# Two-layer token mixer: chunked delta-rule recurrence, matrix-memory layer, gated FFNs

A Trainium2 kernel in Tile, and a series of changes to it. Each change is traced through the code, then its result is given.

Layer 0 builds per-channel-tile operands (`RB`, `LB`, `TT`, `vT`, `bv`) and `chains` then runs a chunked recurrence over 12 steps for two channel tiles, the lanes, in both time directions. A step has four stages: the state `S[k]` is projected into `qs`, `TT` turns that into `W`, `LT` and `W` form the next state, and products of `S[k]` and `W` are summed into `y2`. TensorE writes each product to a PSUM bank; VectorE and ScalarE move it to SBUF, and GpSimd scales the state. The pool `pp` has `bufs=1` and tags "0" to "7", each one 2 KiB bank wide, so tiles of one tag use it in turn. Tile orders accesses through slots and tracked dependencies, while `weave` interleaves the chain with operand preparation that uses other tags; layer 1 and the FFNs follow.

## The kernel

This version passes the check below. Parts that the changes do not touch are left out, as marked.

~~~python
import math
from contextlib import ExitStack, nullcontext
import numpy as np
import concourse.bass as bass
import concourse.tile as tile
from concourse import mybir
F32 = mybir.dt.float32
F32R = mybir.dt.float32r
AF = mybir.ActivationFunctionType
ALU = mybir.AluOpType
PSUM = bass.MemoryType.PSUM
DRAM = bass.MemoryType.DRAM
P = 128
D = 1024
KT = 8
T = 768
TC = 256
TL = 512
EPS = 1e-6
LN_EPS = 64e-5
NH = 22
EH = math.exp(-0.5)
class _Cols:
    def __init__(self):
        self.n = 0
        self.at = {}
    def add(self, name, k):
        self.at[name] = (self.n, k)
        self.n += k
PC = _Cols()
# ... lines 31 to 43 left out
PF = _Cols()
# ... lines 45 to 47 left out
PM = _Cols()
# ... lines 49 to 53 left out
CC = _Cols()
# ... lines 55 to 57 left out
def build(tc, *args, **kw):
    with ExitStack() as ctx:
        _build(ctx, tc, *args, **kw)
def _build(ctx, tc, xall, par, cst, ada_w, ada_t, w_in, w_out, ffn_up, ffn_down, lora, wsT, a_bs, c_in, c_gate, c_out, mneg, parf, parm, out):
    nc = tc.nc
    cp = ctx.enter_context(tc.tile_pool(name="const", bufs=1))
    dr = ctx.enter_context(tc.tile_pool(name="dram", bufs=1, space=DRAM))
    sm = ctx.enter_context(tc.tile_pool(name="small", bufs=1))
    pp = ctx.enter_context(tc.tile_pool(name="psum", bufs=1, space=PSUM))
    turn = {}
    def bank(name, role):
        turn[role] = turn.get(role, -1) + 1
        return pp.tile([P, 512], F32, tag=role[turn[role] % len(role)], name=name)
    par_s = cp.tile([P, PC.n], F32, name="par_s")
    nc.scalar.dma_start(par_s, par)
    cst_s = cp.tile([P, CC.n], F32, name="cst_s")
    nc.scalar.dma_start(cst_s, cst)
    def pc(name, i=0, n=1):
        o, k = PC.at[name]
        return par_s[:, o + i:o + i + n]
    def cc(name):
        o, k = CC.at[name]
        return cst_s[:, o:o + k]
    ident = cc("ident")
    eps_t = cp.tile([P, 4], F32, name="eps_t")
# ... lines 83 to 88 left out
    def load_raw(src, name, pool=None, w=1024):
        raw = (pool or strm.rawp).tile([P, 1024], F32, tag="raw", name=f"raw_{name}", bufs=strm.raw)[:, :w]
        nc.sync.dma_start(raw if len(src.shape) == 2 else raw.rearrange("p (a t) -> p a t", t=src.shape[-1]), src)
        return raw
    def load_w(src, name, pool=None, bufs=2, rawp=None, fine=False):
        raw = load_raw(src, name, rawp)
        pool, nh, nl = (pool, bufs, bufs) if pool else (strm.pool, strm.hi, strm.lo)
        hi = pool.tile([P, 1024], F32R, tag="hi", name=f"hi_{name}", bufs=nh)
        lo = pool.tile([P, 1024], F32R, tag="lo", name=f"lo_{name}", bufs=nl)
        for c in (slice(0, 1024),) if not fine else (slice(0, 512), slice(512, 1024)):
            nc.scalar.activation(hi[:, c], raw[:, c], AF.Copy)
            strm.sub.tensor_tensor(lo[:, c], raw[:, c], hi[:, c].bitcast(F32), ALU.subtract)
        return hi, lo
    def split(h, hi, lo):
        nc.vector.tensor_copy(hi, h)
        nc.vector.tensor_tensor(lo, h, hi.bitcast(F32), ALU.subtract)
    mm = nc.tensor.matmul
    V = nc.vector
    A = nc.scalar
    G = nc.gpsimd
    silu = cp.tile([P, KT, 32], F32, name="silu")
# ... lines 110 to 112 left out
    mod = [cp.tile([P, 2, 48], F32, name=f"mod{l}") for l in range(2)]
    def ada_gen(g, pool, tag, rawb, cols=1024, rtag="araw", width=None):
# ... lines 115 to 117 left out
        for kt in range(KT):
            for c0 in range(0, n, cols):
                pl = pool[(c0 // cols) % len(pool)] if isinstance(pool, list) else pool
                raw = pl.tile([P, width or cols], F32, tag=rtag, name=f"ada{g}{kt}{c0}", bufs=rawb)[:, :cols]
# ... lines 122 to 128 left out
        sb = (pool[0] if isinstance(pool, list) else pool).tile([P, width or 512], F32, tag=rtag, name=f"adasb_{g}", bufs=rawb)[:, :512]
# ... lines 130 to 138 left out
    srow = dr.tile([16, P], F32, name="srow")
    def silu_rows(role):
        t = sm.tile([P, 2, KT], F32, tag="srt", name="srt")
        V.tensor_copy(t, silu[:, :, 0:2].rearrange("p k c -> p c k"))
        pt = bank("srp", role)
        nc.tensor.transpose(pt[0:16, 0:P], t.rearrange("p c k -> p (c k)"), ident)
        r = sm.tile([16, P], F32, tag="ggr", name="srr")
        V.tensor_copy(r, pt[0:16, 0:P])
        nc.scalar.dma_start(srow, r)
    def ada_sums(rows, place):
# ... lines 149 to 152 left out
        for i in range(56):
            l, c = divmod(i + 40, 48)
            o = PC.at[f"ada_b{l}"][0] + c
            acc = sm.tile([P, 2, 2], F32, tag="aac", name=f"aac{i}", bufs=3)
# ... lines 157 to 166 left out
    def scale_vec(l, which):
        t = cp.tile([P, 2, 8], F32, name=f"gsc{l}{which}")
        nm = ("mix_pre", "ffn_pre")[which] + str(l)
        mi = (1, 4)[which]
        for cnd in range(2):
            nc.vector.scalar_tensor_tensor(t[:, cnd, :], mod[l][:, cnd, mi * 8:mi * 8 + 8], 1.0,
                                           pc(nm, 0, 8), ALU.add, ALU.mult)
        gsc[(l, which)] = t
    def rstd_of(a, b, name):
        r = sm.tile([P, 1], F32, tag="rstd", name=f"rstd_{name}", bufs=6)
        G.tensor_scalar(r, a, b, EPS, ALU.add, ALU.add)
        G.tensor_tensor(r, r, eps_t[:, 2:3], ALU.pow)
        return r
    def rstd_from(ss, name, inv_n, np_=P):
        r = sm.tile([P, 1], F32, tag="rstd", name=f"rstd_{name}", bufs=6)
        nc.gpsimd.tensor_scalar(r, ss, inv_n, EPS, ALU.mult, ALU.add)
        nc.gpsimd.tensor_tensor(r, r, eps_t[:, 2:3], ALU.pow)
        return r
    def norm_T(l, which, xt, hT, pool, scaled, t0, nt, cnd, role):
# ... lines 186 to 189 left out
        for i in range(t0, t0 + nt):
            q = []
            for hf in range(2):
                q.append(sm.tile([P, 1], F32, tag="sq", name=f"sn_{l}{which}{i}{hf}", bufs=12))
                j = pool.tile([P, 512], F32, tag="cv", name=f"nj_{l}{which}{i}{hf}", bufs=3)
# ... lines 195 to 201 left out
        for kt in range(KT):
# ... lines 203 to 205 left out
            h = pool.tile([P, 512], F32, tag="hf", name=f"hf_{l}{which}{t0}{kt}", bufs=2)
# ... lines 207 to 209 left out
    def proj_pass(unit, hT, name, role, g):
        wh = unit[0].rearrange("p (k c) -> p k c", k=KT)
        wl = unit[1].rearrange("p (k c) -> p k c", k=KT)
        p = bank(f"{'pc' if g else 'pl'}_{name}", role)[:, :(TL, TC)[g]]
        hh, hl = hT[2 * g:2 * g + 2]
        for kt in range(KT):
            mm(p, wh[:, kt, :], hh[:, kt], start=(kt == 0), stop=False)
            mm(p, wh[:, kt, :], hl[:, kt], start=False, stop=False)
            mm(p, wl[:, kt, :], hh[:, kt], start=False, stop=(kt == KT - 1))
        return p
    def proj_cm(unit, hT, name, role, ctx_too=True):
        return proj_pass(unit, hT, name, role, 0), proj_pass(unit, hT, name, role, 1) if ctx_too else None
    def h_tiles(pool, name, ctx_too=True):
        return [(pool[tg] if isinstance(pool, dict) else pool).tile([P, KT, w], F32R, tag=f"{tg}_{hl}", name=f"{name}_{tg}{hl}")
                for tg, w in (("lat", TL), ("ctx", TC))[:2 if ctx_too else 1] for hl in ("hi", "lo")]
    def conv3(dst, src, w0, w1, w2, n, bias=None):
        if bias is None:
            nc.scalar.activation(dst, src, AF.Copy, scale=w1)
        else:
            nc.scalar.activation(dst, src, AF.Identity, scale=w1, bias=bias)
        nc.vector.scalar_tensor_tensor(dst[:, 1:n], src[:, 0:n - 1], w0, dst[:, 1:n], ALU.mult, ALU.add)
        nc.vector.scalar_tensor_tensor(dst[:, 0:n - 1], src[:, 1:n], w2, dst[:, 0:n - 1], ALU.mult, ALU.add)
    mixd = dr.tile([8, P, T], F32, name="mixd")
    def woven(*gens):
        live = [[g[0], 0, g[1], g[2] if len(g) > 2 else 0.0] for g in gens]
        while live:
            k = min(range(len(live)), key=lambda j: live[j][3] + (1 - live[j][3]) * (live[j][1] + 0.5) / live[j][2])
            try:
                next(live[k][0])
                live[k][1] += 1
            except StopIteration:
                live.pop(k)
            yield
    def weave(*gens):
        for _ in woven(*gens):
            pass
    def part_of(g, n):
        for _ in range(n):
            next(g)
            yield
    def run(gen):
        for _ in gen:
            pass
    grow = [dr.tile([4, D], F32, name=f"grow{l}") for l in range(2)]
    def gate_rows(l, which, role):
        gg = sm.tile([P, 2, 8], F32, tag="gg", name=f"gg{l}{which}")
        m = (2, 5)[which] * 8
        nm = ("mix_post", "ffn_post")[which] + str(l)
        for cnd in range(2):
            V.tensor_tensor(gg[:, cnd], mod[l][:, cnd, m:m + 8], pc(nm, 0, 8), ALU.mult)
        pt = bank(f"ggt{l}{which}", role)
        nc.tensor.transpose(pt[0:16, 0:P], gg.rearrange("p a b -> p (a b)"), ident)
        gr = sm.tile([16, P], F32, tag="ggr", name=f"ggr{l}{which}")
        V.tensor_copy(gr, pt[0:16, 0:P])
        nc.sync.dma_start(grow[l][which * 2:which * 2 + 2].rearrange("r (k p) -> (r k) p", p=P), gr)
    with ExitStack() as lx:
        keep = lx.enter_context(tc.tile_pool(name="keep0", bufs=1))
        sgd = keep.tile([P, T], F32, name="sgd")
        tx = ExitStack()
        wkT = tx.enter_context(tc.tile_pool(name="inv0", bufs=1, side="right"))
        rx = ExitStack()
        wkR = rx.enter_context(tc.tile_pool(name="strm0", bufs=1, side="right"))
        hx = ExitStack()
        hp = hx.enter_context(tc.tile_pool(name="hT0", bufs=1, side="right"))
        hT = h_tiles(hp, "h0")
        strm.pool, strm.rawp, strm.sub = wkR, wkR, nc.gpsimd
        with ExitStack() as nx:
            npool = nx.enter_context(tc.tile_pool(name="nrm0", bufs=1))
            xt = [npool.tile([P, D], F32, tag="xt", name=f"x0_{i}", bufs=6) for i in range(6)]
# ... lines 279 to 284 left out
            xT = npool.tile([P, KT, T], F32, name="xT0")
            for (t0, nt, c0) in ((2, 4, 0), (0, 2, TL)):
                dgs = []
                for i in range(t0, t0 + nt):
                    ss = sm.tile([P, 1], F32, tag="ss", name=f"ss_00{i}", bufs=6)
                    j = npool.tile([P, D], F32, tag="nj", name=f"nj_00{i}")
# ... lines 291 to 313 left out
        wkS = lx.enter_context(tc.tile_pool(name="set3", bufs=1))
        ex = ExitStack()
        wkP = ex.enter_context(tc.tile_pool(name="prep0", bufs=1, side="right"))
        lw = wkP.tile([P, 1024], F32, name="lw")
        nc.scalar.dma_start(lw, lora[:, 0:1024])
        wsT_s = wkR.tile([P, 512], F32, name="wsT_s")
        scm = wkP.tile([P, T], F32, name="scm")
        G.memset(scm, 1.0)
        G.memset(scm.rearrange("p (c t) -> p c t", t=64)[:, :, 0:1], 0.0)
        hw0 = wkP.tile([P, 16], F32, name="hw0")
        V.tensor_scalar(hw0[:, 0:8], pc("w0", 0, 8), 0.5, None, ALU.mult)
        V.tensor_scalar(hw0[:, 8:16], pc("a0", 0, 8), 0.5, None, ALU.mult)
        hka = wkP.tile([P, 8], F32, name="hka")
# ... lines 327 to 331 left out
        twd = wkP.tile([P, T], F32, name="twd")
        adt = wkP.tile([P, T], F32, name="adt")
        prbank = lambda name: bank(name, "2435")
        def unit(col, name):
            return proj_cm(load_w(w_in[col], f"win{col}"), hT, name, "01")
        def lora_in(i, dst, fn, sc):
            pl, pcx = lps[i] if i < 2 else unit(20 + i, f"lora{i}")
            A.activation(dst[:, 0:TC], pcx, fn, scale=sc)
            A.activation(dst[:, TC:T], pl, fn, scale=sc)
        def conv_tile(col, pool, tag, name, bufs=1):
            pl, pcx = unit(col, name)
            y = pool.tile([P, T], F32, tag=tag, name=name, bufs=bufs)
            ci = col - 8
            for (a, n, src) in ((0, TC, pcx), (TC, TL, pl)):
                conv3(y[:, a:a + n], src, pc("shift0", ci), pc("shift1", ci), pc("shift2", ci), n)
            return y
        def bcast_mm(lhsT, rhs, name, bk):
            pb = bk(f"{name}b")
            mm(pb[:, :TC], lhsT, rhs[:, 0:TC], start=True, stop=True)
            pa = bk(f"{name}a")
            mm(pa, lhsT, rhs[:, TC:T], start=True, stop=True)
            return ((slice(0, TC), pb[:, :TC]), (slice(TC, T), pa))
        def rev(ap, d):
            return ap[:, ::-1] if d else ap
        st = {}
        setd = [dr.tile([P, 9216], F32, name=f"setd{ct}") for ct in range(3)]
        SET = (("RB", 3072), ("LB", 3072), ("TT", 1536), ("vT", T), ("bv", T))
        def set_tiles(pool, ct):
            return {k: pool.tile([P, n], F32, tag=k, name=f"{k}{ct}", bufs=1) for k, n in SET}
        def set_part(ct, k):
            o = 0
            for kk_, n in SET:
                if kk_ == k:
                    return setd[ct][:, o:o + n]
                o += n
        c3 = lambda t: t.rearrange("p (c t) -> p c t", t=64)
        def prep_e(ct, kT, rT):
            s = st[ct]
            W = lambda tag, name: wkP.tile([P, T], F32, tag=tag, name=f"{name}{ct}", bufs=TMP if tag == "tmp" else 1)
# ... lines 371 to 373 left out
            for sl, pb in bcast_mm(B64, sq, f"kkn{ct}", prbank):
                V.tensor_scalar(rn[:, sl], pb, 1e-12, None, ALU.max)
            A.activation(rn, rn, AF.Ln)
            A.activation(rn, rn, AF.Exp, scale=-0.5)
# ... lines 378 to 385 left out
            for d in range(2):
                n = f"{ct}_{d}"
                r0 = 64 * d
                def up(wofs, src, nm):
                    w = lw[r0:r0 + 64, wofs + ct * 128:wofs + ct * 128 + 128]
                    pb = prbank(f"{nm}b{n}")
                    mm(pb[:, :TC], w, src[r0:r0 + 64, 0:TC], start=True, stop=True)
                    pa = prbank(f"{nm}a{n}")
                    mm(pa, w, src[r0:r0 + 64, TC:T], start=True, stop=True)
                    return pa, pb[:, :TC]
                sl_l, sl_c = (slice(TC, T), slice(0, TC)) if d == 0 else (slice(0, TL), slice(TL, T))
# ... lines 397 to 409 left out
                Pe = wkP.tile([P, 12, 65], F32, tag="Pe", name=f"Pe{n}", bufs=2)
# ... lines 411 to 415 left out
                yield
                rb, lb = RBv[:, d * 12:d * 12 + 12], LBv[:, d * 12:d * 12 + 12]
                V.tensor_tensor(rb[:, :, 0, :], c3(rev(kk, d)), Pe[:, :, 0:64], ALU.mult)
                bt = W("tmp", f"bt{d}_")
                V.scalar_tensor_tensor(bt, a, 1.0, rev(kkh, d), ALU.add, ALU.mult)
                A.activation(a, a, AF.Identity, scale=hka[:, ct:ct + 1], bias=hka[:, 4 + ct:5 + ct])
                V.tensor_tensor(lb[:, :, 0, :], c3(bt), c3(Pi), ALU.mult)
                yield
                V.tensor_tensor(rb[:, :, 1, :], c3(rev(rT, d)), Pe[:, :, 1:65], ALU.mult)
                V.tensor_tensor(a, a, rev(kT, d), ALU.mult)
                V.tensor_tensor(lb[:, :, 1, :], c3(a), c3(Pi), ALU.mult)
# ... lines 427 to 438 left out
        def prep_n(ct):
# ... lines 440 to 442 left out
            NF = wkT.tile([P, 2, 32, 32], F32, tag="NF", name=f"NF{ct}")
            G.memset(NF[:, 0, 24:32, :], 0.0)
            for g8 in range(3):
                px, py = bank(f"nx{ct}{g8}", "23"), bank(f"ny{ct}{g8}", "45")
                for k in range(8):
                    u = g8 * 8 + k
                    mm(px[0:64, k * 64:k * 64 + 64], LBv[0:64, u, 0, :], RBv[0:64, u, 0, :], start=True, stop=True)
                    mm(py[64:128, k * 64:k * 64 + 64], LBv[64:128, u, 0, :], RBv[64:128, u, 0, :], start=True, stop=True)
                us = slice(g8 * 8, g8 * 8 + 8)
                for (pp, b0, e) in ((px, 0, A), (py, 64, V)):
                    p3 = pp.rearrange("p (u t) -> p u t", t=64)
                    cpy = e.copy if e is A else e.tensor_copy
# ... lines 455 to 463 left out
        def prep_t(ct, prbank):
            s = st[ct]
            NF = s["NF"]
            Ai = wkT.tile([P, 32, 32], F32, tag="Ai", name=f"Ai{ct}")
            V.transpose(Ai, NF[:, 0].rearrange("p u t -> p t u"))
            On = wkT.tile([P, 24, 32], F32, tag="On", name=f"On{ct}")
            V.transpose(On, NF[:, 1, 0:24])
            Ti = wkT.tile([P, 32, 32], F32, tag="Ti", name=f"Ti{ct}")
            G.memset(Ti, 0.0)
            G.memset(Ti.rearrange("p a b -> p (a b)")[:, 0:1024:33], 1.0)
            for s_ in range(31):
                m = 31 - s_
                for e, tag, c0, c1 in ((V, "fs", 0, min(s_ + 1, SPLIT)), (G, "fg", SPLIT, s_ + 1)):
# ... lines 477 to 479 left out
                    tp = wkT.tile([P, 272 if tag == "fs" else FGN], F32, tag=tag, name=f"{tag}{ct}{s_}")
# ... lines 481 to 486 left out
            Td = wkT.tile([P, 32, 32], F32, tag="Ai", name=f"Td{ct}")
            Tn = wkT.tile([P, 32, 32], F32, tag="Tn", name=f"Tn{ct}")
            V.transpose(Td, Ti)
            V.transpose(Tn, Ti.rearrange("p t s -> p s t"))
            s["TT"] = wkS.tile([P, 1536], F32, tag="TT", name=f"TT{ct}")
            TT = c3(s["TT"])
# ... lines 493 to 498 left out
            Wm = wkT.tile([P, 24, 32], F32, tag="Ai", name=f"Wm{ct}")
            for (u0, nu) in ((0, 16), (16, 8)):
                for b0 in (0, 64):
                    pw = prbank(f"w{ct}{u0}{b0}")
                    for k in range(nu):
                        mm(pw[b0:b0 + 32, k * 32:k * 32 + 32], On[b0 + 32:b0 + 64, u0 + k, :],
                           TT[b0 + 32:b0 + 64, u0 + k, 32:64], start=True, stop=True)
                    A.copy(Wm[b0:b0 + 32, u0:u0 + nu, :], pw[b0:b0 + 32, 0:nu * 32].rearrange("p (u t) -> p u t", t=32))
                yield
            for (u0, nu) in ((0, 16), (16, 8)):
                for b0 in (0, 64):
                    pw = prbank(f"t{ct}{u0}{b0}")
                    for k in range(nu):
                        mm(pw[b0:b0 + 32, k * 32:k * 32 + 32], Tn[b0:b0 + 32, :, u0 + k],
                           Wm[b0:b0 + 32, u0 + k, :], start=True, stop=True)
                    V.tensor_copy(TT[b0:b0 + 32, u0:u0 + nu, 32:64],
                                  pw[b0:b0 + 32, 0:nu * 32].rearrange("p (u t) -> p u t", t=32))
# ... lines 516 to 518 left out
        crit = lambda n: tc.high_priority(offset=n) if n else nullcontext()
        hsl = (slice(0, 64), slice(64, 128))
        def prep_g(ct, g):
            s = st[ct]
            n = f"{ct}{g}"
            rb, lb = s["rb"][g], s["lb"][g]
            AZ = ch.tile([P, 2, 8, 128], F32, tag="AZ", name=f"AZ{n}", bufs=4)
            for d in range(2):
                xs = [bank(f"az{n}{d}{h}", "01") for h in range(2)]
                for j in range(4):
                    for h in range(2):
                        mm(xs[h][:, j * 128:j * 128 + 128], lb(d, j)[hsl[h]], rb(d, j)[hsl[h]], start=True, stop=True)
                for h in range(2):
                    V.tensor_tensor(AZ[:, h, 4 * d:4 * d + 4], xs[h].rearrange("p (u t) -> p u t", t=128),
                                    maskA.unsqueeze(1).to_broadcast([P, 4, 128]), ALU.mult)
                yield
            LT = ch.tile([P, 8, 128], F32, tag="LT", name=f"LT{n}", bufs=4)
            W = ch.tile([P, 8, 2, 64], F32, tag="W", name=f"W{n}", bufs=4)
            Q0 = ch.tile([P, 8, 64], F32, tag="Q0", name=f"Q0{n}", bufs=4)
            for d in range(2):
                x = bank(f"lt{n}{d}", "01")
                for j in range(4):
                    nc.tensor.transpose(x[:, j * 128:j * 128 + 128], lb(d, j), ident)
                A.copy(LT[:, 4 * d:4 * d + 4], x.rearrange("p (u t) -> p u t", t=128))
                x = bank(f"vt{n}{d}", "01")
                for j in range(4):
                    c = (4 * g + j + 8 * d) % 12 * 64
                    nc.tensor.transpose(x[:, j * 128:j * 128 + 128], s["vp"][d][:, c:c + 128], ident)
                A.copy(W[64:128, 4 * d:4 * d + 4], x[64:128].rearrange("p (u h t) -> p u h t", h=2, t=64))
                yield
            x = bank(f"q0{n}", "01")
            for k in range(8):
                for h in range(2):
                    mm(x[hsl[h], k * 64:k * 64 + 64], AZ[64:128, h, k, 0:64], W[64:128, k, h], start=True, stop=True)
            A.copy(Q0, x.rearrange("p (u t) -> p u t", t=64))
            s["g"][g] = AZ, LT, W, Q0
            yield
        def chains(cts, y2):
            dh = [(d, h) for d in range(2) for h in range(2)]
            S = [None, None]
            for i in range(12):
                g, j = divmod(i, 4)
                us = (i, 12 + (8 + i) % 12)
                cks = (i, 11 - (8 + i) % 12)
                lane = []
                for k, ct in enumerate(cts):
                    s = st[ct]
                    n = f"{ct}_{i}"
                    lane.append((k, s, n, *s["g"][g], bank(f"c{n}", "24"[k]), bank(f"y{n}", "56"[k])))
                lo, hi = min(cks), max(cks)
                rv = lambda ap, d: ap[:, ::-1] if d else ap
                reg = lambda b, q: b[:, q * 128:q * 128 + 128].rearrange("p (d t) -> p d t", d=2)
                out = lambda b, q, d, h, r=None: b[hsl[h if r is None else r], q * 128 + d * 64:q * 128 + d * 64 + 64]
                w2 = lambda tag, k, n, bufs=1: ch.tile([P, 2, 64], F32, tag=f"{tag}{k}", name=f"{tag}{n}", bufs=bufs)
                qs, sp = [None, None], [None, None]
                for k, s, n, AZ, LT, W, Q0, pb, py in lane:
                    with crit(CR):
                        if i:
                            for d, h in dh:
                                mm(out(pb, 0, d, h), s["rb"][g](d, j)[hsl[h], 0:64], S[k][hsl[h], d], start=True, stop=True)
                            qs[k] = w2("Qs", k, n)
                            V.tensor_tensor(qs[k], reg(pb, 0), Q0[:, j:8:4], ALU.add)
                            for d, h in dh:
                                mm(out(py, 0, int(cks[d] == hi), h), S[k][hsl[h], d], rv(s["rb"][g](d, j)[hsl[h], 64:128], d),
                                   start=not d, stop=False, skip_group_check=True)
# ... lines 584 to 587 left out
                for k, s, n, AZ, LT, W, Q0, pb, py in lane:
                    pe = bank(f"e{n}", "3")
                    with crit(CR):
                        for d, h in dh:
                            mm(out((pb, pe)[h], 1, d, 0), s["tt"][g](d, j)[hsl[h]],
                               qs[k][hsl[h], d] if i else Q0[hsl[h], 4 * d + j], start=True, stop=True)
                        A.copy(W[0:64, j:8:4, 0], reg(pb, 1)[0:64])
                        V.tensor_copy(W[0:64, j:8:4, 1], reg(pe, 1)[0:64])
                yield
                Sn = [None, None]
                for k, s, n, AZ, LT, W, Q0, pb, py in lane:
                    if i < 11:
                        with crit(CR):
                            for d, h in dh:
                                mm(out(pb, 2, d, h), LT[:, 4 * d + j, h * 64:h * 64 + 64], W[:, 4 * d + j, h], start=True, stop=True)
                            Sn[k] = w2("S", k, n, 2)
                            for d in range(2):
                                pl = s["PL"][:, us[d]:us[d] + 1]
                                if i:
                                    V.scalar_tensor_tensor(Sn[k][:, d], reg(pb, 2)[:, d], pl, sp[k][:, d], ALU.mult, ALU.add)
                                else:
                                    V.tensor_scalar(Sn[k][:, d], reg(pb, 2)[:, d], pl, None, ALU.mult)
                yield
                first = i < 2 or 4 <= i < 8
                for k, s, n, AZ, LT, W, Q0, pb, py in lane:
                    for d, h in dh:
                        mm(out(py, 0, int(cks[d] == hi), h), W[:, 4 * d + j, h], rv(AZ[:, h, 4 * d + j, 64:128], d),
                           start=not i, stop=True, skip_group_check=True)
                    yv = c3(y2[:, k])[:, lo:hi + 1:hi - lo]
                    if first:
                        A.copy(yv, reg(py, 0))
                    else:
                        V.tensor_tensor(yv, reg(py, 0), yv, ALU.add)
                S = Sn
                yield
        def finish(cts, y2, roles):
            cbank = [lambda name, r=r: bank(name, r) for r in roles]
            parts = (slice(0, TC), slice(TC, T))
            work = []
            for k, ct in enumerate(cts):
                y, yc = y2[:, k], late["p"].tile([P, T], F32, tag="ep", name=f"yc{ct}", bufs=2)
                work.append((ct, yc, y, cbank[k]))
                for sl, pb in bcast_mm(cc("Cen"), y, f"cen{ct}", cbank[k]):
                    V.tensor_copy(yc[:, sl], pb)
# ... lines 632 to 649 left out
        def sgu(g):
            role = "7" if g == 3 else "67"
            pl, pcx = unit(g, f"u{g}")
            ug = wkR.tile([P, T], F32, tag="ug", name=f"ug{g}", bufs=1)
# ... lines 654 to 657 left out
            vg = wkR.tile([P, T], F32, tag="vg", name=f"vg{g}", bufs=1)
            A.activation(vg[:, 0:TC], pcx, AF.Gelu_apprx_tanh)
            A.activation(vg[:, TC:T], pl, AF.Gelu_apprx_tanh)
            bsb = wkR.tile([P, P], F32, tag="bsb", name=f"bsb{g}")
            nc.sync.dma_start(bsb, a_bs[:, g * 128:g * 128 + 128].to_broadcast([P, P]))
            yield
            for (t0, nt) in ((0, 2), (2, 4)):
                pt = bank(f"vt{g}{t0}", role)
                for i in range(nt):
                    tk = t0 + i
                    nc.tensor.transpose(pt[:, i * 128:i * 128 + 128], vg[:, tk * 128:tk * 128 + 128], ident)
                vns = []
                for i in range(nt):
                    tk = t0 + i
                    ss = sm.tile([P, 1], F32, tag="ss", name=f"sgss{g}{tk}", bufs=6)
                    vn = wkR.tile([P, P], F32, tag="vn", name=f"vn{g}{tk}", bufs=5)
                    A.activation(vn, pt[:, i * 128:i * 128 + 128], AF.Square, accum_out=ss)
                    r = rstd_from(ss, f"sg{g}{tk}", 1.0 / 128)
                    V.tensor_scalar(vn, pt[:, i * 128:i * 128 + 128], r, None, ALU.mult)
                    vns.append(vn)
                pz = bank(f"pz{g}{t0}", role)
                for i in range(nt):
                    mm(pz[:, i * 128:i * 128 + 128], vns[i], wsT_s[:, g * 128:g * 128 + 128], start=True, stop=True)
                w = nt * 128
                o = vg[:, t0 * 128:t0 * 128 + w]
# ... lines 683 to 690 left out
        def ada_job(jobs, pool, rawb, *how):
            for g in jobs:
                yield from ada_gen(g, pool, "7", rawb, *how)
        def kr(ct):
            st[ct] = {}
            for c0, tag in ((12, "kT"), (8, "rT")):
                st[ct][tag] = conv_tile(c0 + ct, wkP, tag, f"{tag}{ct}", 2)
                yield
        def v(ct):
            st[ct]["vT"] = conv_tile(16 + ct, wkS, "vT", f"vT{ct}")
            yield
        def chained(*gens):
            for g in gens:
                yield from g
        def start_prep(ct):
            PLt = keep.tile([P, 24], F32, name=f"PL{ct}")
            st[ct]["PL"] = PLt
            for k, n in SET:
                if k not in ("vT", "TT"):
                    st[ct][k] = wkS.tile([P, n], F32, tag=k, name=f"{k}{ct}")
            return prep_e(ct, st[ct]["kT"], st[ct]["rT"])
        TMP = 5
        SPLIT, FGN = 32, 1
# ... lines 714 to 718 left out
        SG = chained(*[sgu(g) for g in range(4)])
        def part(n):
            for _ in range(n):
                next(SG)
                yield
        NA = (4, 6, 6)
# ... lines 725 to 734 left out
        rx.close()
        T3 = prep_t(3, lambda name: bank(name, "7"))
        ch = lx.enter_context(tc.tile_pool(name="chain0", bufs=1))
        nc.sync.dma_start(set_part(2, "TT"), st[2]["TT"])
        CR = 60
        def load_v(ct):
            vp = [ch.tile([P, 64 + T], F32, tag=f"vp{d}", name=f"vp{ct}{d}", bufs=2) for d in range(2)]
            for d in range(2):
                G.memset(vp[d][:, 0:64], 0.0)
            if ct < 3:
                nc.sync.dma_start(vp[0][:, 64:], set_part(ct, "vT"))
            else:
                G.tensor_copy(vp[0][:, 64:], st[3]["vT"])
            G.tensor_copy(vp[1][:, 64:], vp[0][:, 64:][:, ::-1])
            st[ct]["vp"] = vp
        def load_g(ct, g):
            s = st[ct]
            for k, key, w in (("lb", "LB", 128), ("rb", "RB", 128), ("tt", "TT", 64)):
                if ct == 3:
                    f = lambda d, j, key=key, w=w: s[key].rearrange("p (u t) -> p u t", t=w)[:, (4 * g if d == 0 else 12 + (8 + 4 * g) % 12) + j]
                else:
                    t = ch.tile([P, 2, 4, w], F32, tag=key, name=f"{key}{ct}{g}", bufs=LBN if key == "LB" else 4)
# ... lines 757 to 762 left out
        def load_bv(ct):
            t = late["p"].tile([P, T], F32, tag="bv", name=f"bvr{ct}", bufs=2)
            nc.sync.dma_start(t, set_part(ct, "bv"))
            st[ct]["bv"] = t
        LBN = 2
        late = {}
        def inverse():
            yield from T3
            tx.close()
            late["p"] = lx.enter_context(tc.tile_pool(name="late0", bufs=1))
            late["lwg"] = late["p"].tile([P, 512], F32, name="lwg")
            nc.scalar.dma_start(late["lwg"], lora[:, 1024:1536])
        def preps(cts, g):
            for ct in cts:
                if g == 0:
                    load_v(ct)
                load_g(ct, g)
            for ct in cts:
                yield from prep_g(ct, g)
        ys = [ch.tile([P, 2, T], F32, name="y01")]
        pairs = ((0, 1), (2, 3))
        C = [chains(pairs[0], ys[0])]
# ... lines 785 to 787 left out
        for b, (k, g) in enumerate(blocks):
            todo = [(part_of(C[k], 16), 16)]
            if b < 5:
                kk_, gg_ = blocks[b + 1]
                todo.append((preps(pairs[kk_], gg_), 10))
            if b == 0:
                todo.append((inverse(), 13))
            elif b < 3:
                todo.append((part_of(ada, 8), 8))
            elif b == 3:
                for ct in range(2):
                    load_bv(ct)
                F01 = finish((0, 1), ys[0], ("7", "7"))
                todo.append((part_of(F01, 5), 5))
            elif b == 4:
                todo.append((F01, 6))
            weave(*todo)
            if b == 2:
                ys.append(late["p"].tile([P, 2, T], F32, name="y23"))
                C.append(chains(pairs[1], ys[1]))
                run(ada)
                gate_rows(0, 0, "7")
# ... lines 810 to 813 left out
    def gate_bcast(l, which, cnd, pool, name):
        gb = gbp.tile([P, D], F32, tag="gb", name=f"gb_{name}")
        r = which * 2 + cnd
        nc.sync.dma_start(gb, grow[l][r:r + 1, :].to_broadcast([P, D]))
        return gb
    def post(o, gb, xin, xout, pool, name, dst=None):
        sq = []
        for hf in range(2):
            q = sm.tile([P, 1], F32, tag="sq", name=f"sq_{name}{hf}", bufs=12)
            j = pool.tile([P, 512], F32, tag="cv", name=f"jk_{name}{hf}", bufs=3)
# ... lines 824 to 826 left out
        for hf in range(2):
            sl = slice(hf * 512, hf * 512 + 512)
            t = pool.tile([P, 512], F32, tag="cv", name=f"pt_{name}{hf}", bufs=3)
# ... lines 830 to 835 left out
        def step(i, k, w, lh, halves=(0, 1)):
            for hf in halves:
                c = slice(hf * 512, hf * 512 + 512)
                f, e = k == kord[0], k == kord[-1]
                j = tiles.index(i)
                hi, lo = lh[0][:, j * 128:j * 128 + 128], lh[1][:, j * 128:j * 128 + 128]
                mm(o[i][hf], hi, w[0][:, c], start=f, stop=False)
                mm(o[i][hf], hi, w[1][:, c], start=False, stop=False)
                mm(o[i][hf], lo, w[0][:, c], start=False, stop=e)
# ... lines 845 to 855 left out
    def ffn(l, xt, hT, ctx_too, after, final=None, beneath=None):
        with ExitStack() as fx:
            hidp = fx.enter_context(tc.tile_pool(name=f"fhid{l}", bufs=1))
            hid = [hidp.tile([P, NH, w], F32, tag=f"hid{g}", name=f"hid{l}{g}") for g, w in ((0, TL), (1, TC))[:2 if ctx_too else 1]]
            fpar = hidp.tile([P, PF.n], F32, name=f"fpar{l}")
            nc.scalar.dma_start(fpar, parf[l])
            sp = fx.enter_context(tc.tile_pool(name=f"fs{l}", bufs=1))
            fill = beneath(sp) if beneath else None
            for j in range(NH):
# ... lines 865 to 874 left out
                cv = sp.tile([P, TL], F32, tag="cv", name=f"cv{l}{j}", bufs=3)
# ... lines 876 to 890 left out
                if ctx_too:
                    cvc = sp.tile([P, TC], F32, tag="cvc", name=f"cvc{l}{j}", bufs=2)
# ... lines 893 to 898 left out
            def group(cnd):
# ... lines 900 to 902 left out
                def lhs(k):
                    hi = sp.tile([P, 512], F32R, tag="hhi", name=f"hhi{l}{cnd}{k}", bufs=3)[:, :w]
                    lo = sp.tile([P, 512], F32R, tag="hlo", name=f"hlo{l}{cnd}{k}", bufs=3)[:, :w]
                    A.activation(hi, hid[cnd][:, k], AF.Copy)
                    V.tensor_tensor(lo, hid[cnd][:, k], hi.bitcast(F32), ALU.subtract)
                    return hi, lo
                def done(i, o):
                    post(o, gb, xt[i], xt[i], sp, f"f{l}{i}", final[(i - 2) * 128:(i - 1) * 128] if l else None)
# ... lines 911 to 919 left out
            if ctx_too:
                g = group(1)
                run(part_of(g, 6))
                xs = hidp.tile([P, 4, D], F32, tag="hid0", name="xs_lat")
                after(sp, 0, lambda i: xs[:, i - 2])
                run(g)
                xc = hidp.tile([P, 2, D], F32, tag="hid1", name="xs_ctx")
                after(sp, 1, lambda i: xc[:, i])
    strm.sub, strm.hi, strm.lo = nc.vector, 3, 3
    xp = ctx.enter_context(tc.tile_pool(name="x", bufs=1))
    H = {tg: ctx.enter_context(tc.tile_pool(name=f"H{tg}", bufs=1, side="right")) for tg in ("lat", "ctx")}
    xcx = ExitStack()
    xcp = ctx.enter_context(tc.tile_pool(name="xc", bufs=1))
    xt = [(xcp if i < 2 else xp).tile([P, D], F32, name=f"x{i}") for i in range(6)]
    strm.pool = ctx.enter_context(tc.tile_pool(name="strm", bufs=1))
    gbp = ctx.enter_context(tc.tile_pool(name="gatebc", bufs=1))
    strm.rawp = ctx.enter_context(tc.tile_pool(name="strmr", bufs=1))
    with ExitStack() as ox:
        wrp = ox.enter_context(tc.tile_pool(name="worw", bufs=1))
        wp = [ox.enter_context(tc.tile_pool(name=f"wo{k}", bufs=1)) for k in range(KT)]
        op = ox.enter_context(tc.tile_pool(name="op0", bufs=1))
# ... lines 941 to 952 left out
        def group(tiles, cnd, role):
            gb = gate_bcast(0, 0, cnd, op, f"o0{cnd}")
            def done(i, o):
                xin = op.tile([P, D], F32, tag="xin", name=f"xin{i}", bufs=2)
                nc.sync.dma_start(xin, xall[i])
                post(o, gb, xin, xt[i], op, f"o0{i}")
            return down(tiles, role, kord, lambda k: W[k], lambda k: [aT[2 * cnd + e][:, k] for e in range(2)],
                        f"o0{cnd}", 2, done)
# ... lines 961 to 964 left out
        wspare = lambda n, i: wp[n // 2].tile([P, D], F32, tag=("hi", "lo")[n % 2], name=f"xs0{i}")
# ... lines 966 to 968 left out
    xd = dr.tile([4, P, D], F32, name="xd")
    hT1 = []
    def to_layer1(pool, cnd, spare):
        if cnd == 0:
            hT1.extend(h_tiles(H, "h1"))
            norm_T(1, 0, xt, hT1, pool, spare, 2, 4, 0, "1357")
            for i in range(2, 6):
                nc.sync.dma_start(xd[i - 2], xt[i])
        else:
            norm_T(1, 0, xt, hT1, pool, spare, 0, 2, 1, "1357")
    def beneath(pool):
        def rows(q):
            return pool.tile([P, 512], F32, tag=("hhi", "hf")[q // 2], name=f"srb{q}", bufs=3 - q // 2)
        def place(name, kind):
            return pool.tile([P, 512], F32, tag=("hhi", "hlo")[kind == "raw"], name=name, bufs=3)
        return ada_sums(rows, place)
# ... lines 985 to 987 left out
    with ExitStack() as ox:
        with ExitStack() as lx:
            pk = lx.enter_context(tc.tile_pool(name="pers1", bufs=1))
            wk = lx.enter_context(tc.tile_pool(name="wk1", bufs=1))
            mpar = pk.tile([P, PM.n], F32, name="mpar")
            nc.scalar.dma_start(mpar, parm)
            def pm(name, i=0, n=1):
                o = PM.at[name][0]
                return mpar[:, o + i:o + i + n]
            R = 64
            csb = pk.tile([P, 8, 6], F32, name="csb")
            colt = pk.tile([P, 18, R], F32, name="colt")
            nmd = dr.tile([R, TL], F32, name="nmd")
            csd = dr.tile([R, 6], F32, name="csd")
            gx = ExitStack()
            rw = gx.enter_context(tc.tile_pool(name="rows", bufs=1, side="right"))
            cols = {}
            def gates():
                rn = rw.tile([R, 4, T], F32, name="rn")
# ... lines 1007 to 1009 left out
                RT = lambda name: rw.tile([R, T], F32, tag=name, name=name)
# ... lines 1011 to 1033 left out
                ms = rw.tile([R, 7], F32, name="ms")
# ... lines 1035 to 1041 left out
                def nat(dst, fn):
                    for d in range(2):
                        q = slice(32 * d, 32 * d + 32)
                        for (a, b) in ((0, TC), (TC, T)):
                            o = dst(q, a, b)
                            if o is not None:
                                fn(o[:, ::-1] if d else o, q, slice(a, b))
# ... lines 1049 to 1051 left out
                t1 = rw.tile([R, T], F32, tag="li", name="t1")
                t2 = rw.tile([R, T], F32, tag="lf", name="t2")
# ... lines 1054 to 1065 left out
                cs = rw.tile([R, 6], F32, name="cs")
# ... lines 1067 to 1083 left out
            cnh = wk.tile([P, 8], F32, name="cnh")
            V.tensor_scalar(cnh, pm("c_norm", 0, 8), 0.5, None, ALU.mult)
            skq = wk.tile([P, 8], F32, name="skq")
            V.tensor_scalar(skq, pm("c_skip", 0, 8), 0.25, None, ALU.mult)
            msk = wk.tile([P, 2, P], F32, name="msk")
# ... lines 1089 to 1091 left out
            def front(h):
                xcs, zs = [], []
                zt = (xp.tile([P, D], F32, tag="x2", name=f"z{h}") if h % 2 else
                      xcp.tile([P, D], F32, tag="x0", name=f"z{h}")).rearrange("p (k t) -> p k t", k=2)
                for k2 in range(2):
# ... lines 1097 to 1099 left out
                    xm = (xp.tile([P, T], F32, tag="x5", name=f"xm{ct}") if k2 else
                          wk.tile([P, T], F32, tag="xm", name=f"xm{ct}"))
                    cv = wk.tile([P, T], F32, tag="cv1", name=f"cv1{ct}")
# ... lines 1103 to 1105 left out
                    xc = (xp.tile([P, T], F32, tag=f"x{3 + k2}", name=f"xc{ct}") if h % 2 else
                          wk.tile([P, T], F32, tag="xc", name=f"xc{ct}", bufs=2))
# ... lines 1108 to 1120 left out
            def qkv(h):
                qT = xcp.tile([P, D], F32, tag="x1", name=f"qT{h}").rearrange("p (k t) -> p k t", k=2)
                kT = wk.tile([P, 2, TL], F32, tag="kT", name=f"kTc{h}")
                kt_ = [wk.tile([P, 6, 256], F32R, tag=f"ktok{e}", name=f"ktok{e}{h}") for e in range(2)]
                vt = wk.tile([P, 6, 258], F32, tag="vtok", name=f"vtok{h}")
                G.memset(vt[:, :, 256:258], 1.0)
                for k2 in range(2):
# ... lines 1128 to 1130 left out
                    for w in range(3):
                        b = wk.tile([P, 32, 4], F32, tag="bd", name=f"bd{ct}{w}", bufs=3)
# ... lines 1133 to 1157 left out
            def back(h):
                qT, kT, kt_, vt = qk[h]
                nmt = gbp.tile([P, D], F32, tag="gb", name=f"nmt{h}").rearrange("p (d t) -> p d t", d=2)
                for d in range(2):
                    nc.sync.dma_start(nmt[:, d], nmd[32 * d + h:32 * d + h + 1, :].to_broadcast([P, TL]))
                St = wk.tile([P, 4, P], F32, tag="St", name=f"St{h}")
# ... lines 1164 to 1169 left out
                hs = [wk.tile([P, 256], F32, tag="hsum", name=f"hs{h}{n}", bufs=4) for n in range(4)]
                seen = set()
                C = [None, None]
                for i in range(6):
                    for d in range(2):
                        n = i if d == 0 else (1 - i if i < 2 else 7 - i)
                        nm = f"{h}{i}{d}"
                        if n >= 2:
                            m = n - 2
                            Dm = wk.tile([P, P], F32, tag="Dm", name=f"Dm{nm}", bufs=2)
# ... lines 1180 to 1186 left out
                            it = wk.tile([P, 258], F32, tag="it", name=f"it{nm}", bufs=2)
# ... lines 1188 to 1191 left out
                            dn = sm.tile([P, 1], F32, tag="dn", name=f"dn{nm}", bufs=4)
# ... lines 1193 to 1200 left out
                        if i < 5:
                            vw = [wk.tile([P, 258], F32R, tag=f"vw{e}", name=f"vw{e}{nm}", bufs=2) for e in range(2)]
                            A.activation(vw[0], vt[:, n], AF.Copy, scale=col(3, n, d, h))
                            V.scalar_tensor_tensor(vw[1], vt[:, n], col(3, n, d, h), vw[0].bitcast(F32), ALU.mult, ALU.subtract)
                            Cn = C[d] or wk.tile([P, 2, 258], F32, tag=f"C{d}", name=f"C{nm}", bufs=1)
# ... lines 1206 to 1217 left out
            def head_out(h):
                hs, (xcs, zs) = hs4[h], hd[h]
                for m in range(4):
                    q = sm.tile([P, 1], F32, tag="ss", name=f"hq{h}{m}", bufs=6)
                    it = wk.tile([P, 258], F32, tag="it", name=f"hj{h}{m}", bufs=2)
# ... lines 1223 to 1238 left out
            op = ox.enter_context(tc.tile_pool(name="act1", bufs=1, side="right"))
            ah = op.tile([P, KT, TL], F32R, name="ah1")
            al = op.tile([P, KT, TL], F32R, name="al1")
# ... lines 1242 to 1249 left out
        with tc.tile_pool(name="op1", bufs=1) as op2:
            gb = gate_bcast(1, 0, 0, op2, "o1")
            def done(i, o):
                xin = op2.tile([P, D], F32, tag="xin", name=f"xin1{i}", bufs=4)
                nc.sync.dma_start(xin, xd[i - 2])
                xt[i] = xp.tile([P, D], F32, tag=f"x{i}", name=f"xb{i}")
                post(o, gb, xin, xt[i], op2, f"o1{i}")
# ... lines 1257 to 1259 left out
            norm_T(1, 1, xt, hT, op2, lambda i: op2.tile([P, D], F32, tag="xin", name=f"xs1{i}", bufs=4), 2, 4, 0, "02461357")
# ... lines 1261 to 1264 left out
    def put(name, v, cols=PC, dst=par):
        o, k = cols.at[name]
        dst[:, o:o + k] = np.ascontiguousarray(v.reshape(k, P).T)
# ... lines 1268 to 1298 left out
    def putc(name, v):
        o, k = CC.at[name]
        cst[:, o:o + k] = v
# ... lines 1302 to 1334 left out
def kernel(**inputs):
# ... lines 1336 to 1340 left out
    for name, a in packed.items():
        a = np.ascontiguousarray(a)
        arrays[f"in_{name}_dram"] = a
        args.append(nc.dram_tensor(f"in_{name}_dram", a.shape, mybir.dt.from_np(a.dtype), kind="ExternalInput").ap())
    out = nc.dram_tensor("out_0_dram", (TL, D), F32, kind="ExternalOutput").ap()
# ... lines 1346 to 1350 left out
~~~

## The check

Each version is built for the chip and then run in the instruction-level simulator with its race detector on. The run must end, and the outputs must be finite and agree with the reference within bounds. A version can fail by a data race (a PSUM bank conflict among them), a semaphore race, a deadlock, NaN or inf, wrong values, a read of memory that it has not written, or a refusal by the build. The simulator fills memory that was never written with NaN and refuses most reads of bytes that still belong to an earlier tile. Tile gives a tile its slot at its first write; tiles of one tag take their slots in the order in which the code first writes them, while other ready work may be reordered; a deadlock over slots is found when the kernel is built.

## Change 1, to the kernel above

~~~diff
--- before.py
+++ after.py
@@ -578,9 +578,6 @@
                                 mm(out(pb, 0, d, h), s["rb"][g](d, j)[hsl[h], 0:64], S[k][hsl[h], d], start=True, stop=True)
                             qs[k] = w2("Qs", k, n)
                             V.tensor_tensor(qs[k], reg(pb, 0), Q0[:, j:8:4], ALU.add)
-                            for d, h in dh:
-                                mm(out(py, 0, int(cks[d] == hi), h), S[k][hsl[h], d], rv(s["rb"][g](d, j)[hsl[h], 64:128], d),
-                                   start=not d, stop=False, skip_group_check=True)
                         if 0 < i < 11:
                             sp[k] = w2("SP", k, n)
                             G.tensor_tensor(sp[k], S[k], s["PL"][:, us[0]:us[1] + 1:us[1] - us[0]].unsqueeze(2).to_broadcast([P, 2, 64]), ALU.mult)
~~~

The four matmuls per lane that put the product of `S[k]` and the right half of `s["rb"]` into `py` when `i` is nonzero are removed. Two things are to be checked: whether `y2` still receives every term it needs for `i` > 0, and whether the remaining `py` matmuls with `start=not i` meet written-bits in the state they rely on.

Before the diff, `py` collects two products for `i` > 0: `S[k]` with the right half of `s["rb"]`, and `W` with `AZ`. Afterwards only the second remains, so `y2` lacks the state term in 11 of 12 steps. That is a fault of values, which shows only when the outputs are compared at the end.

At `i` = 0 the four remaining matmuls run with `start` true, `d` = 0 before `d` = 1. Here `cks` is (0, 3), so `d` = 0 writes columns 0-63 and `d` = 1 columns 64-127. The Trainium skill, "PSUM — Partial Sum Buffer", states that a start clears the written-bits of the whole bank in the quadrants written. After `d` = 1, only columns 64-127 have bits set.

At `i` = 1 `cks` is (1, 2), so the columns are the same, and `start=not i` is false. Lane 0's new tile has the same bank, tag "5", which no other matmul of `chains` touches. Its `d` = 1 matmuls find set bits and add onto the step 0 tile's bytes. This read is refused in step 1, long before any comparison; a chip would add the stale sums.

Verdict: it reads memory that it has not written, or goes out of bounds.

Result: the version read memory that it had not written, or went out of bounds.

~~~text
RuntimeError: Attempt to read data for psum tensor y0_1_3723 (id: 209) accessed memory that's potentially conflicting with
  - y0_0_3580 (line 70, 
~~~

## Change 2, to the kernel above

~~~diff
--- before.py
+++ after.py
@@ -609,10 +609,16 @@
                                     V.tensor_scalar(Sn[k][:, d], reg(pb, 2)[:, d], pl, None, ALU.mult)
                 yield
                 first = i < 2 or 4 <= i < 8
-                for k, s, n, AZ, LT, W, Q0, pb, py in lane:
-                    for d, h in dh:
-                        mm(out(py, 0, int(cks[d] == hi), h), W[:, 4 * d + j, h], rv(AZ[:, h, 4 * d + j, 64:128], d),
-                           start=not i, stop=True, skip_group_check=True)
+                lo, hi = min(cks), max(cks)
+                for k, s, n, AZ, LT, W, Q0, pb, pe in lane:
+                    py = bank(f"y{n}", "6")
+                    for d in range(2):
+                        rv = lambda ap: ap[:, ::-1] if d else ap
+                        for h in range(2):
+                            o = out(py, 0, int(cks[d] == hi), h)
+                            mm(o, W[:, 4 * d + j, h], rv(AZ[:, h, 4 * d + j, 64:128]), start=True, stop=not i)
+                            if i:
+                                mm(o, S[k][hsl[h], d], rv(s["rb"][g](d, j)[hsl[h], 64:128]), start=False, stop=True)
                     yv = c3(y2[:, k])[:, lo:hi + 1:hi - lo]
                     if first:
                         A.copy(yv, reg(py, 0))
~~~

The last loop takes a new `py` from bank "6" and forms the `W` and `S[k]` products there as one group per `d` and `h`, while the earlier `py` matmuls stay. Two things are to be checked: whether old and new `py` tiles can take tag "6" in turn, and whether each `start=True` in `py` leaves the other groups' sums intact.

For `i` > 0 the first writes in tag "6" come in this order: lane 1's old tile in the first loop, lane 0's new `py`, lane 1's new `py`. The old tile has only its four matmuls as accessors and is free when they finish. Lane 0's new tile is read into `yv` by code that stands before lane 1's first write. Each tile waits only for earlier code, so one slot suffices. The old tiles are never read.

In the new `py`, each `d`, `h` pair issues the `W` matmul with `start=True` and then, if `i`, the `S[k]` matmul with `start=False`. The Trainium skill, "PSUM — Partial Sum Buffer", says a start clears bits and not data, and that matmul writes land in issue order. The pair for `d` = 0 is complete before `d` = 1 starts in the same partitions, at other columns; `h` separates partitions 0-63 from 64-127.

`S = Sn` follows the loop, so `S[k]` is still the entering state; its tag has two slots, so `Sn[k]` was written to the other one. The one-argument `rv` is replaced at the top of the next step.

Verdict: it passes the check.

Result: the version passed the check.

## Change 3, on top of change 2

~~~diff
--- before.py
+++ after.py
@@ -556,6 +556,7 @@
         def chains(cts, y2):
             dh = [(d, h) for d in range(2) for h in range(2)]
             S = [None, None]
+            roles = ("23", "45")
             for i in range(12):
                 g, j = divmod(i, 4)
                 us = (i, 12 + (8 + i) % 12)
@@ -571,22 +572,18 @@
                 out = lambda b, q, d, h, r=None: b[hsl[h if r is None else r], q * 128 + d * 64:q * 128 + d * 64 + 64]
                 w2 = lambda tag, k, n, bufs=1: ch.tile([P, 2, 64], F32, tag=f"{tag}{k}", name=f"{tag}{n}", bufs=bufs)
                 qs, sp = [None, None], [None, None]
-                for k, s, n, AZ, LT, W, Q0, pb, py in lane:
+                for k, s, n, AZ, LT, W, Q0, pb, pe in lane:
                     with crit(CR):
                         if i:
                             for d, h in dh:
                                 mm(out(pb, 0, d, h), s["rb"][g](d, j)[hsl[h], 0:64], S[k][hsl[h], d], start=True, stop=True)
                             qs[k] = w2("Qs", k, n)
                             V.tensor_tensor(qs[k], reg(pb, 0), Q0[:, j:8:4], ALU.add)
-                            for d, h in dh:
-                                mm(out(py, 0, int(cks[d] == hi), h), S[k][hsl[h], d], rv(s["rb"][g](d, j)[hsl[h], 64:128], d),
-                                   start=not d, stop=False, skip_group_check=True)
                         if 0 < i < 11:
                             sp[k] = w2("SP", k, n)
                             G.tensor_tensor(sp[k], S[k], s["PL"][:, us[0]:us[1] + 1:us[1] - us[0]].unsqueeze(2).to_broadcast([P, 2, 64]), ALU.mult)
                 yield
-                for k, s, n, AZ, LT, W, Q0, pb, py in lane:
-                    pe = bank(f"e{n}", "3")
+                for k, s, n, AZ, LT, W, Q0, pb, pe in lane:
                     with crit(CR):
                         for d, h in dh:
                             mm(out((pb, pe)[h], 1, d, 0), s["tt"][g](d, j)[hsl[h]],
@@ -595,7 +592,7 @@
                         V.tensor_copy(W[0:64, j:8:4, 1], reg(pe, 1)[0:64])
                 yield
                 Sn = [None, None]
-                for k, s, n, AZ, LT, W, Q0, pb, py in lane:
+                for k, s, n, AZ, LT, W, Q0, pb, pe in lane:
                     if i < 11:
                         with crit(CR):
                             for d, h in dh:
~~~

The early `S[k]` matmuls into `py` and the bank "3" tile are removed, and the lane's `y{n}` bank, tag "5" or "6", now serves as `pe`. Two things are to be checked: whether lane 1's `pe` is fully read before the later `py` tiles take tag "6", and whether the `S[k]` term reaches `y2` exactly once.

Lane 1's `pe`, in tag "6", is written by its two `h` = 1 matmuls, partitions 0-63, columns 128-255. `V.tensor_copy(W[0:64, j:8:4, 1], reg(pe, 1)[0:64])` reads exactly those and is the tile's last access. The last loop's first `py` needs the same single slot and is written later in the code, so it waits for that copy. Lane 0's `py`, lane 1's `py` and the next step's `pe` follow in turn, each after the read of the one before.

The same waits separate row tiles: `pe` is fed from stationary partitions 64-127 into partitions 0-63, while the `S[k]` matmuls for `h` = 0 come from partitions 0-63. In tag "5" lane 0's `pe` is the only tile that `chains` writes in a step, and both its matmuls use one row tile.

The `S[k]` product for `y2` now stands in one place, `mm(o, S[k][hsl[h], d], ...)` under `if i:`. It adds to the columns that the `W` matmul has just started, and `yv` is taken from that sum. At `i` = 0, where `S` holds `None`, it is skipped. Each `d`, `h` thus contributes once.

Verdict: it passes the check.

Result: the version passed the check.

## Change 4, to the kernel above

~~~diff
--- before.py
+++ after.py
@@ -561,6 +561,7 @@
                 us = (i, 12 + (8 + i) % 12)
                 cks = (i, 11 - (8 + i) % 12)
                 lane = []
+                pe = bank(f"e{cts[0]}_{i}", "3")
                 for k, ct in enumerate(cts):
                     s = st[ct]
                     n = f"{ct}_{i}"
@@ -586,13 +587,12 @@
                             G.tensor_tensor(sp[k], S[k], s["PL"][:, us[0]:us[1] + 1:us[1] - us[0]].unsqueeze(2).to_broadcast([P, 2, 64]), ALU.mult)
                 yield
                 for k, s, n, AZ, LT, W, Q0, pb, py in lane:
-                    pe = bank(f"e{n}", "3")
                     with crit(CR):
                         for d, h in dh:
                             mm(out((pb, pe)[h], 1, d, 0), s["tt"][g](d, j)[hsl[h]],
                                qs[k][hsl[h], d] if i else Q0[hsl[h], 4 * d + j], start=True, stop=True)
                         A.copy(W[0:64, j:8:4, 0], reg(pb, 1)[0:64])
-                        V.tensor_copy(W[0:64, j:8:4, 1], reg(pe, 1)[0:64])
+                        V.tensor_copy(W[0:64, j:8:4, 1], reg(pe, k)[0:64])
                 yield
                 Sn = [None, None]
                 for k, s, n, AZ, LT, W, Q0, pb, py in lane:
~~~

One `pe` from bank "3" is taken per step `i` and shared by both lanes, and `V.tensor_copy` reads `reg(pe, k)` from it. Two things are to be checked: whether each lane's matmuls write the column block of `pe` that its copy reads, and whether lane 0's result in the shared `pe` is read before lane 1's matmuls touch it.

Both lanes issue `mm(out((pb, pe)[h], 1, d, 0), ...)`, whose block index is the constant 1. With `h` = 1 each lane therefore writes partitions 0-63, columns 128-191 and 192-255 of the shared tile. The copy takes `reg(pe, k)`, that is columns 0-127 for `k` = 0 and 128-255 for `k` = 1. Lane 1's read matches its writes; lane 0's read lies wholly in columns that no matmul writes in this tile.

The order between lanes is sound. Lane 0's `V.tensor_copy` stands before lane 1's matmuls, and Tile tracks the accesses to the bank, so lane 1 writes only after that copy.

The first step already meets the wrong column block. The shared tile receives the slot of tag "3" at lane 0's first `h` = 1 matmul. Columns 0-127 keep what an earlier holder left, such as `prep_n`'s `px` from role "23", which covers 512 columns. Lane 0's copy at `i` = 0 reads those foreign bytes, and the simulator refuses. On a chip `W` would receive stale data for `h` = 1.

Verdict: it reads memory that it has not written, or goes out of bounds.

Result: the version read memory that it had not written, or went out of bounds.

~~~text
RuntimeError: Attempt to read data for psum tensor e0_0_3579 (id: 196) accessed memory that's potentially conflicting with
  - nx32_3263 (line 70, 
~~~

## Change 5, to the kernel above

~~~diff
--- before.py
+++ after.py
@@ -564,14 +564,14 @@
                 for k, ct in enumerate(cts):
                     s = st[ct]
                     n = f"{ct}_{i}"
-                    lane.append((k, s, n, *s["g"][g], bank(f"c{n}", "24"[k]), bank(f"y{n}", "56"[k])))
+                    lane.append((k, s, n, *s["g"][g], bank(f"c{n}", "24"[k]), bank(f"e{n}", "3"), bank(f"y{n}", "56"[k])))
                 lo, hi = min(cks), max(cks)
                 rv = lambda ap, d: ap[:, ::-1] if d else ap
                 reg = lambda b, q: b[:, q * 128:q * 128 + 128].rearrange("p (d t) -> p d t", d=2)
                 out = lambda b, q, d, h, r=None: b[hsl[h if r is None else r], q * 128 + d * 64:q * 128 + d * 64 + 64]
                 w2 = lambda tag, k, n, bufs=1: ch.tile([P, 2, 64], F32, tag=f"{tag}{k}", name=f"{tag}{n}", bufs=bufs)
                 qs, sp = [None, None], [None, None]
-                for k, s, n, AZ, LT, W, Q0, pb, py in lane:
+                for k, s, n, AZ, LT, W, Q0, pb, pe, py in lane:
                     with crit(CR):
                         if i:
                             for d, h in dh:
@@ -585,8 +585,7 @@
                             sp[k] = w2("SP", k, n)
                             G.tensor_tensor(sp[k], S[k], s["PL"][:, us[0]:us[1] + 1:us[1] - us[0]].unsqueeze(2).to_broadcast([P, 2, 64]), ALU.mult)
                 yield
-                for k, s, n, AZ, LT, W, Q0, pb, py in lane:
-                    pe = bank(f"e{n}", "3")
+                for k, s, n, AZ, LT, W, Q0, pb, pe, py in lane:
                     with crit(CR):
                         for d, h in dh:
                             mm(out((pb, pe)[h], 1, d, 0), s["tt"][g](d, j)[hsl[h]],
@@ -595,7 +594,7 @@
                         V.tensor_copy(W[0:64, j:8:4, 1], reg(pe, 1)[0:64])
                 yield
                 Sn = [None, None]
-                for k, s, n, AZ, LT, W, Q0, pb, py in lane:
+                for k, s, n, AZ, LT, W, Q0, pb, pe, py in lane:
                     if i < 11:
                         with crit(CR):
                             for d, h in dh:
@@ -609,7 +608,7 @@
                                     V.tensor_scalar(Sn[k][:, d], reg(pb, 2)[:, d], pl, None, ALU.mult)
                 yield
                 first = i < 2 or 4 <= i < 8
-                for k, s, n, AZ, LT, W, Q0, pb, py in lane:
+                for k, s, n, AZ, LT, W, Q0, pb, pe, py in lane:
                     for d, h in dh:
                         mm(out(py, 0, int(cks[d] == hi), h), W[:, 4 * d + j, h], rv(AZ[:, h, 4 * d + j, 64:128], d),
                            start=not i, stop=True, skip_group_check=True)
~~~

The call `bank(f"e{n}", "3")` moves from the second loop into the construction of `lane`, and the four loops unpack `pe` from the tuple. Two things are to be checked: whether both lanes' `pe` tiles, requested together, can take the single slot of tag "3" in turn, and whether every unpacking gives `pb`, `pe` and `py` their intended banks.

Two tiles of tag "3" are now requested per step while `lane` is built, against one slot, since `pp` has `bufs=1`. A request holds nothing; the slot is given at the first write. Lane 0's `pe` is first written by its `h` = 1 matmuls in the second loop and last read by `V.tensor_copy(W[0:64, j:8:4, 1], reg(pe, 1)[0:64])`. Lane 1's first write stands after that copy, so its wait for the slot depends only on earlier code. The next step's `pe` waits in the same way for lane 1's copy. Between request and write, the printed generators woven beside the chain draw on tags "0", "1" and "7".

The tuple is `k, s, n`, the four members of `s["g"][g]`, then the banks `c{n}`, `e{n}`, `y{n}`: ten entries. All four loops unpack ten names ending in `pb, pe, py`, so `pb` is tag "2" or "4", `pe` tag "3" and `py` tag "5" or "6". The matmuls write columns 128-255 of `pe`, and `reg(pe, 1)` reads those columns.

Verdict: it passes the check.

Result: the version passed the check.

## Change 6, on top of change 3

~~~diff
--- before.py
+++ after.py
@@ -564,10 +564,9 @@
                 lane = []
                 for k, ct in enumerate(cts):
                     s = st[ct]
+                    AZ, LT, W, Q0 = s["g"][g]
                     n = f"{ct}_{i}"
-                    lane.append((k, s, n, *s["g"][g], bank(f"c{n}", "24"[k]), bank(f"y{n}", "56"[k])))
-                lo, hi = min(cks), max(cks)
-                rv = lambda ap, d: ap[:, ::-1] if d else ap
+                    lane.append((k, s, n, AZ, LT, W, Q0, bank(f"c{n}", "24"[k]), bank(f"e{n}", "35"[k])))
                 reg = lambda b, q: b[:, q * 128:q * 128 + 128].rearrange("p (d t) -> p d t", d=2)
                 out = lambda b, q, d, h, r=None: b[hsl[h if r is None else r], q * 128 + d * 64:q * 128 + d * 64 + 64]
                 w2 = lambda tag, k, n, bufs=1: ch.tile([P, 2, 64], F32, tag=f"{tag}{k}", name=f"{tag}{n}", bufs=bufs)
@@ -583,7 +582,8 @@
                             sp[k] = w2("SP", k, n)
                             G.tensor_tensor(sp[k], S[k], s["PL"][:, us[0]:us[1] + 1:us[1] - us[0]].unsqueeze(2).to_broadcast([P, 2, 64]), ALU.mult)
                 yield
-                for k, s, n, AZ, LT, W, Q0, pb, pe in lane:
+                for k, s, n, AZ, LT, W, Q0, pb, py in lane:
+                    pe = bank(f"e{n}", "3")
                     with crit(CR):
                         for d, h in dh:
                             mm(out((pb, pe)[h], 1, d, 0), s["tt"][g](d, j)[hsl[h]],
~~~

The lane's second bank becomes `e{n}` on "35"[k], the outer `lo`, `hi` and `rv` go, and the second loop takes its own `pe` from bank "3". Two things are to be checked: whether every remaining use of `lo`, `hi` and `rv` has a definition before it, and whether the second loop's `pe` can obtain tag "3" beside the lane's `e{n}` tiles.

In the version it starts from, the first loop writes `pb`, `qs` and `sp` only; no line there names `lo`, `hi` or `rv`. Their uses are all in the last loop. `lo, hi = min(cks), max(cks)` stands directly before that loop, and `rv` is assigned inside `for d in range(2)` ahead of both matmuls, reading the current `d`. Every use therefore follows a definition in the same step.

The lane's `e{n}` tiles, on tags "3" and "5", are bound to `pe` or `py` in the loops but are never an operand where they are bound. Without a write they take no slot. The second loop replaces `pe` by its own tag "3" tile before any matmul, and the last loop replaces `py` by a tag "6" tile.

In each step lane 0's `pe` gets two `h` = 1 matmuls at columns 128-255, is read by `V.tensor_copy`, and yields the single slot to lane 1's. All these matmuls take stationary partitions 64-127, so one row tile writes quadrants 0 and 1 of that bank.

Verdict: it passes the check.

Result: the version passed the check.

## Change 7, on top of change 3

~~~diff
--- before.py
+++ after.py
@@ -564,10 +564,9 @@
                 lane = []
                 for k, ct in enumerate(cts):
                     s = st[ct]
+                    AZ, LT, W, Q0 = s["g"][g]
                     n = f"{ct}_{i}"
-                    lane.append((k, s, n, *s["g"][g], bank(f"c{n}", "24"[k]), bank(f"y{n}", "56"[k])))
-                lo, hi = min(cks), max(cks)
-                rv = lambda ap, d: ap[:, ::-1] if d else ap
+                    lane.append((k, s, n, AZ, LT, W, Q0, bank(f"c{n}", "24"[k]), bank(f"e{n}", "35"[k])))
                 reg = lambda b, q: b[:, q * 128:q * 128 + 128].rearrange("p (d t) -> p d t", d=2)
                 out = lambda b, q, d, h, r=None: b[hsl[h if r is None else r], q * 128 + d * 64:q * 128 + d * 64 + 64]
                 w2 = lambda tag, k, n, bufs=1: ch.tile([P, 2, 64], F32, tag=f"{tag}{k}", name=f"{tag}{n}", bufs=bufs)
@@ -592,7 +591,7 @@
                         V.tensor_copy(W[0:64, j:8:4, 1], reg(pe, 1)[0:64])
                 yield
                 Sn = [None, None]
-                for k, s, n, AZ, LT, W, Q0, pb, pe in lane:
+                for k, s, n, AZ, LT, W, Q0, pb, py in lane:
                     if i < 11:
                         with crit(CR):
                             for d, h in dh:
~~~

The lane's second bank becomes `e{n}` on "35"[k], the outer `lo`, `hi` and `rv` are removed, and the third loop unpacks that bank as `py`. Two things are to be checked: whether each later use of `lo`, `hi`, `rv`, `pe` and `py` finds the intended value, and whether tags "3" and "5" are free for `pe` in each step.

The outer `lo`, `hi` and `rv` had no reader left before the last loop, since the first loop of the version it starts from writes only `pb`, `qs` and `sp` and names none of the three. The last loop is preceded by `lo, hi = min(cks), max(cks)` and defines `rv` for each `d` before calling it. The third loop unpacks the lane's bank as `py` but uses only `pb`. The last loop then rebinds `py` with `py = bank(f"y{n}", "6")` before the first matmul into it. The second loop unpacks the lane's bank as `pe`, which is the tile meant there.

`"35"[k]` gives lane 0 tag "3" and lane 1 tag "5". Within `chains` no other tile now uses either tag, so each has one tile per step. Its two `h` = 1 matmuls write partitions 0-63, columns 128-255; `V.tensor_copy` reads `reg(pe, 1)[0:64]`, exactly that area, and is the last access. The next step's tile is written after that copy. Both matmuls use stationary partitions 64-127, so different row tiles do not meet in the bank.

Verdict: it passes the check.

Result: the version passed the check.

## Change 8, on top of change 3

~~~diff
--- before.py
+++ after.py
@@ -572,13 +572,16 @@
                 out = lambda b, q, d, h, r=None: b[hsl[h if r is None else r], q * 128 + d * 64:q * 128 + d * 64 + 64]
                 w2 = lambda tag, k, n, bufs=1: ch.tile([P, 2, 64], F32, tag=f"{tag}{k}", name=f"{tag}{n}", bufs=bufs)
                 qs, sp = [None, None], [None, None]
-                for k, s, n, AZ, LT, W, Q0, pb, pe in lane:
+                for k, s, n, AZ, LT, W, Q0, pb, py in lane:
                     with crit(CR):
                         if i:
                             for d, h in dh:
                                 mm(out(pb, 0, d, h), s["rb"][g](d, j)[hsl[h], 0:64], S[k][hsl[h], d], start=True, stop=True)
                             qs[k] = w2("Qs", k, n)
                             V.tensor_tensor(qs[k], reg(pb, 0), Q0[:, j:8:4], ALU.add)
+                            for d, h in dh:
+                                mm(out(py, 0, int(cks[d] == hi), h), S[k][hsl[h], d], rv(s["rb"][g](d, j)[hsl[h], 64:128], d),
+                                   start=not d, stop=False, skip_group_check=True)
                         if 0 < i < 11:
                             sp[k] = w2("SP", k, n)
                             G.tensor_tensor(sp[k], S[k], s["PL"][:, us[0]:us[1] + 1:us[1] - us[0]].unsqueeze(2).to_broadcast([P, 2, 64]), ALU.mult)
~~~

The early `S[k]` matmuls return, writing to the lane's `y{n}` bank under the name `py`, the tile that the second loop unpacks as `pe`. Two things are to be checked: whether the groups left at `stop=False` in that tile leave the `pe` matmuls and `reg(pe, 1)` correct, and whether `y2` receives the `S[k]` term exactly once.

The early matmuls write columns 0-127 of the lane's tile; the `pe` matmuls write columns 128-255, and `reg(pe, 1)` reads only those. The groups left at `stop=False` here, issued with `skip_group_check=True`, have no effect of their own, and each `pe` matmul starts with `start=True`, so bits and columns would give the right values.

Columns 0-127 of that tile are never read. The last loop forms the `S[k]` product again in its own `py`, so `y2` receives the term once.

What remains is the bank itself. At `i` = 1, lane 0, the `h` = 0 early matmuls have stationary partitions 0-63 and write partitions 0-63 of tag "5". The `h` = 1 `pe` matmuls have stationary partitions 64-127 and write the same partitions of the same bank. Their wait is for `qs[k]`, which depends on the `pb` matmuls issued before the early ones, so no wait covers the early four. The Trainium skill, "PSUM — Partial Sum Buffer", states that different row tiles may not write one bank quadrant together. With 64 columns each, this is a collision on the chip too.

Verdict: it fails with a data race.

Result: the version failed with a data race.

~~~text
PsumBankConflict: PSUM bank conflict (core 0): PE WRITE(y0_1_3723) and the earlier PE WRITE(y0_1_3723) both use PSUM bank 5, partitions 0-31, and nothing orders them: the earlier instruction is PE instruction #1892 and engine PE is only synchronized with PE instructions through #1882. PSUM collision: two Tensor Engine matmuls from different row tiles (stationary operands at SBUF partitions 0 and 64, tiling mode 64x64) write the same PSUM bank quadrant (partitions 0-63 and 0-63) without ordering. The PE array runs different row tiles of one tiling mode concurrently; on trn2 this is NRT error 1004 (PSUM_COLLISION) at 4 or more fp32 columns per matmul and silently wrong sums at 1-2 columns. Order the two with a semaphore wait, or put them on different banks. (neuron-cc's scheduler fences such pairs, in a pass concourse does not run; Tile serializes the accesses to each PSUM bank.)
[cut]
~~~
